# A change to a kernel

A Trainium2 kernel in raw Bass. Each change is traced through the code before it is run; then its result is given, and at the end why.

## The inputs

From the reference program:

~~~python
D_MODEL = 1024
BATCH = 1
SEQ = 256
DEPTH = 2
CONV_W = D_MODEL // 4
CONV_WIDTH = 31
DIFF_HEADS = 4
DIFF_HD = D_MODEL // 16
DIFF_VD = 2 * DIFF_HD
DN_HEADS = 4
DN_HD = D_MODEL // 16
DN_CONV = 5
DN_CHUNK = 64
Q_BLOCK = 128
ROPE_THETA = 10000.0
MIX_WIDTH = CONV_W + DIFF_HEADS * DIFF_VD + DN_HEADS * DN_HD
D_FF = 11 * D_MODEL // 4
N_EXPERTS = 8
TOP_K = 2
D_FF_EXPERT = 7 * D_MODEL // 2
N_DENSE = (DEPTH + 1) // 2
N_MOE = DEPTH // 2
DEEPNORM_ALPHA = (2 * DEPTH) ** 0.25
DEEPNORM_BETA = (8 * DEPTH) ** -0.25
LN_EPS = 1e-5
PROJ_SIZES = (2 * CONV_W,
              DIFF_HEADS * 2 * DIFF_HD,
              DIFF_HEADS * 2 * DIFF_HD,
              DIFF_HEADS * DIFF_VD,
              3 * DN_HEADS * DN_HD,
              DN_HEADS * DN_HD,
              2 * DN_HEADS,
              2 * DN_HEADS)
PROJ_DIM = sum(PROJ_SIZES)
DEPTH_2 = 1
GRID_W = 64
N_HEADS = 8
N_KV_HEADS = 2
HEAD_DIM = 64
GQA_GROUP = N_HEADS // N_KV_HEADS
LRU_BLOCKS = 8
LRU_C = 8.0
def setup_inputs(seed=0):
    out = dict(first_inputs(seed))
    for name, value in second_inputs(seed + 1).items():
        if name != "x":
            out[name + "_2"] = value
    return out
def setup_inputs(seed=0):
    import zlib
    import numpy as np
    out = dict(_drawn_inputs(seed))
    spreads = {}
    factors = {'conv_dw_b': 2.954,
     'conv_ln_g': 5.244,
     'conv_ln_b': 4.141,
     'diff_subln_g': 4.656,
     'dn_norm_g': 8.0,
     'norm1_g_2': 3.325,
     'q_norm_g_2': 25.804,
     'k_norm_g_2': 29.026,
     'ba_f_2': 64.0,
     'bx_f_2': 33.913,
     'ba_b_2': 64.0,
     'bx_b_2': 46.804,
     'norm2_g_2': 14.404,
     'up_conv_b_2': 29.499,
     'final_g_2': 7.941,
     'lru_conv_b_2': 7.78}
    for name, (base, spread) in spreads.items():
        noise = np.random.default_rng([zlib.crc32(name.encode()), seed]).standard_normal(out[name].shape)
        drawn = base * np.exp(spread * noise) if base else spread * noise
        out[name] = __import__('jax').numpy.asarray(drawn.astype(out[name].dtype))
    for name, factor in factors.items():
        out[name] = (out[name] * factor).astype(out[name].dtype)
    return out
~~~

## The kernel

This version passes the check below. Parts that the changes do not touch are left out, as marked.

~~~python
from contextlib import ExitStack
import numpy as np
import concourse.bass as bass
from concourse import mybir
F32 = mybir.dt.float32
F32R = mybir.dt.float32r
ALU = mybir.AluOpType
ACT = mybir.ActivationFunctionType
AX = mybir.AxisListType.X
D = 1024
DC = 8
SLOT = 4096
# ... lines 13 to 71 left out
    def __init__(self, sem, per, base=0):
        self.sem, self.per, self.base = sem, per, base
    def __call__(self, rnd=0, i=-1):
        return self.sem, self.base + rnd * self.per + (i + 1 if i >= 0 else self.per)
class Chain:
    def __init__(self, e, sem):
        self.e, self.sem, self.n = e, sem, 0
# ... lines 79 to 82 left out
    def until(self, n):
        self.e.wait_ge(self.sem, n)
    def wait(self, back=0):
        if self.n > back:
            self.e.wait_ge(self.sem, self.n - back)
class Banks:
# ... lines 89 to 93 left out
        for sem, v in self.emptied.pop(b, ()):
            self.e.wait_ge(sem, v)
        return b
    def until(self, b, *signals):
        self.emptied[b] = signals
# ... lines 99 to 119 left out
def bc(ap, shape):
    return ap.to_broadcast(shape)
# ... lines 122 to 148 left out
    out, use, n = [], 0, len(widths)
# ... lines 150 to 163 left out
ROOT = {n: i for i, n in enumerate([f"{n}{l}" for l in range(2) for n in ("ss", "ssq", "r8", "ln_a", "ln_b")] +
# ... lines 165 to 183 left out
def two_blocks(nc, a):
    ctx = ExitStack()
    with ctx:
# ... lines 187 to 194 left out
        bank = [ctx.enter_context(nc.psum_tensor(f"bank{i}", [128, 512], F32)) for i in range(8)]
# ... lines 196 to 235 left out
        id4 = bc(ident[:, None, :], [128, 4, 128])
        XTf = flat(XT)
        acc = view(XTf, 2, 1024)
        A = Views(arena)
        mixT = A(8, 256)
        dn, dnr, zs = A(6, 256), A(2, 768), A(2, 256)
        bz, gz, tmp = A(2, 8), A(2, 8), A(6, 16)
        kq, ss = A(4, 256), A(2, 8)
# ... lines 244 to 262 left out
        A = Views(arena)
        rw, lg, w8 = A(8, 8), A(2, 8), A(8, 2, 8)
        A = Views(arena)
# ... lines 266 to 270 left out
        TH = [A(4, 256), A(4, 256)]
# ... lines 272 to 297 left out
        dn_turn, dnr_act, dnr_dve = sig("dn_turn", 4), sig("dnr_act", 2), sig("dnr_dve", 2)
        sq_out, ss_out = sig("sq_out", 2), sig("ss_out", 1)
        q_rows, q_dve, q_act = sig("q_rows", 2), sig("q_dve", 1), sig("q_act", 1)
        kq_unit, kq_turn, kq_out = sig("kq_unit", 2), sig("kq_turn", 2), sig("kq_out", 2)
# ... lines 302 to 335 left out
        r_diff, r_sel, flag_out = later(cv_taps, 2, 1), later(cv_var, 2, 1), later(ss_out, 2, 1)
# ... lines 337 to 345 left out
        gelu_out, lru_i, lru_th = later(sg_out, 2, 2), later(eg_out, 2, 8), later(dnr_act, 2, 2)
        lru_a, lru_rt = later(kq_out, 2, 2), later(bz_copy, 2, 2)
        s2_exp, s2_aT, mix_att2 = later(s_exp, 2, 8), later(s_aT, 2, 8), later(mix_att, 2, 2)
        l_abs, l_out, kv2_out = later(g_abs, 2, 1), later(lam_out, 2, 1), later(gz_in, 2, 2)
        q2_rot, xc_out, lru_sq, mix_lru = later(rot_out, 2, 2), later(dn_conv, 2, 4), later(cx_out, 2, 2), later(cv_mid, 2, 1)
# ... lines 351 to 440 left out
        def pe(e):
# ... lines 442 to 464 left out
            def mixer_front(l):
# ... lines 466 to 500 left out
                for t in range(2):
                    e.wait_ge(*kq_unit(l, t))
                    turn(bank[5 + t], [dnr[:, t, tok(j)] for j in range(4)]).then_inc(kq_turn.sem)
            def mixer_attention(l, done):
                B = Banks(e, (4, 5, 6))
                at = MIX[l]
                def rows_in_parts(n, rows, taken):
                    e.wait_ge(*ring_in(n))
                    w = slot(n)
                    for t in range(2):
# ... lines 511 to 514 left out
                        B.until(b, taken[t](l))
                        yield
                def rotary():
                    yield
                    for t in range(2):
# ... lines 520 to 522 left out
                        for h in range(2):
                            b = B.take()
                            turn(bank[b], [qkr[:, t, tok(4 * h + j)] for j in range(4)]).then_inc(qk_turn.sem)
                            B.until(b, qk_out(l, 2 * t + h))
# ... lines 527 to 535 left out
                def scores(n):
# ... lines 537 to 544 left out
                    B.until(b, s_exp(l, n))
                def turn_mix(n):
                    b = B.take()
                    e.wait_ge(*s_mix(l, n))
                    turn(bank[b], [E[:, n % 2, tok(j)] for j in range(2)]).then_inc(s_turn.sem)
                    B.until(b, s_aT(l, n))
                def out(n):
                    h = n // 2
                    b = B.take()
                    e.wait_ge(*s_aT(l, n))
                    sums(bank[b][:, 0:128], [(aT[:, n % 2, tok(j)], vr[:, j, tok(h)]) for j in range(2)]).then_inc(att.sem)
                    B.until(b, att_y(l, n))
                for i in range(10):
                    if i < 8:
                        scores(i)
                    yield
                    if 1 <= i < 9:
                        turn_mix(i - 1)
                    yield
                    if i >= 2:
                        out(i - 2)
                    yield
                for _ in range(3):
                    yield
                for t in range(2):
                    b = B.take()
                    e.wait_ge(*y_norm(l, t))
                    turn(bank[b], [yr[:, t, tok(j)] for j in range(4)]).then_inc(y_turn.sem)
                    B.until(b, mix_att(l, t))
                    yield
                e.wait_ge(*mix_cv(l))
                e.wait_ge(*mix_att(l))
                for s in range(2):
                    e.wait_ge(*ring_in(at + 6 + s))
                    w = slot(at + 6 + s)
                    for t in range(2):
                        while s + t == 2 and "delta" not in done:
                            yield
                        b = 4 + 2 * s + t
                        for q in range(6):
                            e.matmul(bank[b][:, :], mixT[:, q, tok(t)], w[:, q, :], start=q == 0, stop=False)
                            if q % 3 == 2:
                                yield
            def mixer_conv(l):
                for _ in range(2):
                    yield
                e.wait_ge(*cv_taps(l))
                sums(bank[7][:, 0:256], [(C("mean256"), cc_[:, j, :]) for j in range(2)]).then_inc(cv_sum.sem)
                yield
                yield
                e.wait_ge(*cv_sq(l))
                sums(bank[7][:, 0:256], [(C("mean256"), sg[:, j, :]) for j in range(2)]).then_inc(cv_sum.sem)
                yield
                yield
                yield
                e.wait_ge(s_pw, 16 * (l + 1))
                e.wait_ge(*cv_silu(l))
                sums(bank[7][:, 0:256], [(pw[:, j, 0:128], cc_[:, j, :]) for j in range(2)])
# ... lines 603 to 608 stand in the diff
                    p = 64 * (h % 2)
                    return kq[p:p + 64, 2 + h // 2, tok(t)]
                def qT(h, t):
                    p = 64 * (h % 2)
                    return kq[p:p + 64, h // 2, tok(t)]
                def each(b, f, hs=range(4)):
                    last = None
                    for h in hs:
                        last = e.matmul(heads(b)[:, h, :], *f(h), start=True, stop=True)
                    return last
                def begin(step):
                    for dr in range(2):
                        i, t = 2 * step + dr, step if dr == 0 else 1 - step
                        G, tri, g4 = groups[l][i], C(f"tri{dr}"), gz[:, t, 4 * dr:4 * dr + 4]
                        b = B.take()
                        e.matmul(bank[b][:, 0:4], tri, g4, start=True, stop=True)
                        e.matmul(bank[b][:, 8:12], C("ones"), g4, start=True, stop=True).then_inc(g_sum.sem)
                        B.until(b, gl_out(l, i))
                        b = B.take()
                        each(b, lambda h: (bc(g4[:, h:h + 1], [128, 128]), tri)).then_inc(g_mat.sem)
                        B.until(b, dec_in(l, i))
                        yield
                def products(step):
                    for dr in range(2):
                        i, t = 2 * step + dr, step if dr == 0 else 1 - step
                        G = groups[l][i]
                        b = B.take()
                        each(b, lambda h: (kT(h, t), kT(h, t)), (0, 2)).then_inc(kk_even.sem)
                        e.wait_ge(*kk_even(l, i))
                        each(b, lambda h: (kT(h, t), kT(h, t)), (1, 3)).then_inc(kk_odd.sem)
                        B.until(b, kk_dec(l, i))
                        b = B.take()
                        b4 = bz[:, t, 4 * dr:4 * dr + 4]
                        each(b, lambda h: (bc(b4[:, h:h + 1], [128, 128]), ident)).then_inc(b_mat.sem)
                        B.until(b, L_out(l, i))
                        b = B.take()
                        each(b, lambda h: (kT(h, t), qT(h, t)), (0, 2)).then_inc(qk_even.sem)
                        e.wait_ge(*qk_even(l, i))
                        each(b, lambda h: (kT(h, t), qT(h, t)), (1, 3)).then_inc(qk_odd.sem)
                        B.until(b, Q_out(l, i))
                        yield
                def invert():
                    for k in range(LEVELS):
                        last = k == LEVELS - 1
                        for step in range(2):
                            for dr in range(2):
                                i = 2 * step + dr
                                G, n = groups[l][i], 4 * (k - 1) + i
                                b = B.take()
                                if k == 0:
                                    e.wait_ge(*masked(l, i))
                                    for h in range(4):
                                        ins = e.transpose(heads(b)[:, h, :], G.LM[:, h, :], ident)
                                    ins.then_inc(lm_turn.sem)
                                    B.until(b, inv_X0(l, i))
                                else:
                                    e.wait_ge(*(X_out(l, n - 4) if k > 1 else inv_X0(l, i)))
                                    each(b, lambda h: (G.LT[:, h, :], G.X[:, h, :])).then_inc(inv_P.sem)
                                    B.until(b, P_out(l, n))
# ... lines 668 to 670 left out
                        for step in range(2):
                            for dr in range(2):
# ... lines 673 to 681 left out
                                B.until(b, X_out(l, n))
# ... lines 683 to 685 left out
                        for step in range(2):
                            for dr in range(2):
# ... lines 688 to 693 left out
                                B.until(b, XT_out(l, n))
# ... lines 695 to 697 left out
                def solved():
                    for i in range(4):
# ... lines 700 to 706 left out
                        B.until(b, u_out(l, i))
                        if i > 1:
                            b = B.take()
                            each(b, lambda h: (pair(G.Rk, h // 2), G.XT[:, h, :])).then_inc(w_mm.sem)
                            B.until(b, w_out(l, i - 2))
                        if i % 2:
                            yield
                def state(step):
                    if step == 1:
                        for dr in range(2):
# ... lines 717 to 723 left out
                            B.until(b, v_out(l, dr))
                        yield
                    for dr in range(2):
# ... lines 727 to 735 left out
                        B.until(b, o_out(l, i))
# ... lines 737 to 741 left out
                        B.until(b, st_out(l, i))
# ... lines 743 to 755 left out
                for t in range(2):
# ... lines 757 to 759 left out
                    B.until(b, mix_dn(l, t))
# ... lines 761 to 964 left out
            def third_front():
# ... lines 966 to 973 left out
                def lru(dr, js):
                    for j in js:
# ... lines 976 to 981 left out
                        B.until(b, lru_i(0, 4 * dr + j))
# ... lines 983 to 990 left out
                n = IN2_AT + 3
                e.wait_ge(*ring_in(n))
                w = slot(n)
                for j in js:
                    o = bank[j // 2][:, 256 * (j % 2):256 * (j % 2) + 256]
                    sums(o, cols_of(w, j)[0:4], stop=False)
                    yield
                    ins = sums(o, cols_of(w, j)[4:8], start=False)
                    if j % 2:
                        ins.then_inc(gate_mm.sem)
                    yield
            def third_turns():
                for t in range(2):
                    e.wait_ge(*q2_rot(0, t))
                    turn(bank[2 + 2 * t], [qk[:, t, tok(j)] for j in range(4)]).then_inc(q2_turn.sem)
                    turn(bank[3 + 2 * t], [qk[:, t, 512 + 128 * j:640 + 128 * j] for j in range(2)]).then_inc(q2_turn.sem)
            def third_lru():
                e.wait_ge(*mix_lru(0))
                e.wait_ge(*gelu_out(0))
                for s in range(2):
                    e.wait_ge(*ring_in(OUT2_AT + s))
                    w = slot(OUT2_AT + s)
                    for t in range(2):
                        for q in range(4):
                            e.matmul(bank[2 * s + t][:, :], mixT2[:, 4 + q, tok(t)], w[:, 4 + q, :], start=q == 0, stop=False)
                            if q % 2:
                                yield
            def third_attention(gates, rest):
                B = Banks(e, (6, 7, 4, 5))
                def scores(n):
                    h, t = n // 2, n % 2
                    b = B.take()
                    for m in range(2):
                        p = 64 * m
                        if m:
                            e.wait_ge(*score2(0, 2 * n))
                        e.matmul(bank[b][:, 256 * m:256 * m + 256], qT2[p:p + 64, h, tok(t)], kT2[p:p + 64, h // 2, :],
                                 start=True, stop=True).then_inc(score2.sem)
                    B.until(b, s2_exp(0, n))
                def turn_s(n):
                    b = B.take()
                    e.wait_ge(*s2_exp(0, n))
                    turn(bank[b], [E2[:, n % 3, tok(j)] for j in range(4)]).then_inc(s2_turn.sem)
                    B.until(b, s2_aT(0, n))
                def out(n):
                    g, k = n // 4, n % 2
                    b = B.take()
                    e.wait_ge(*s2_aT(0, n))
                    for m in range(2):
                        ins = sums(bank[b][:, 64 * m:64 * m + 64],
                                   [(aT2[:, k, 256 * m + 128 * j:256 * m + 128 * j + 128], vr2[:, j, 64 * g:64 * g + 64])
                                    for j in range(2)])
                    ins.then_inc(att2.sem)
                    B.until(b, att2_y(0, n))
# ... lines 1045 to 1051 stand in the diff
                        if i > 6:
# ... lines 1053 to 1059 stand in the diff
                    e.wait_ge(*att2_y(0, 6 + t))
                    turn(bank[b], [yo[:, t, tok(j)] for j in range(4)]).then_inc(y2_turn.sem)
                    next(rest, None)
            def third():
                third_front()
                e.wait_ge(*q2_out(0))
                for _ in third_gates((0, 1)):
                    pass
                e.wait_ge(*kv2_out(0))
                e.wait_ge(*lru_i(0))
                third_turns()
                gates, rest = third_gates((2, 3)), third_lru()
                next(gates)
                e.wait_ge(*q2_T(0))
                third_attention(gates, rest)
                for _ in rest:
                    pass
                e.wait_ge(*mix_att2(0))
                project_out(2, mixT2, (0, 1, 2, 3), OUT2_AT)
            def last_feed():
                turn_split(HN2, 1, lambda t, h: [rms_out(1, 2 * t + h)])
                up, npair = Banks(e, (0, 1, 2, 3)), FF2 // 256
                for i, (kind, k, _, _) in enumerate(last_ff):
                    p = FF2_P + i
                    hi, lo = take_piece(p)
                    q = k % 2
                    if kind == "d":
                        e.wait_ge(*up_l(k))
                        for c in range(2):
                            for t in range(2):
                                for n in range(2):
                                    ins = three(bank[4 + 2 * t + n][:, :], e_th[q][:, 2 * c + t, :], e_tl[q][:, 2 * c + t, :],
                                                hi[:, 1024 * c + 512 * n:1024 * c + 512 * n + 512],
                                                lo[:, 1024 * c + 512 * n:1024 * c + 512 * n + 512],
                                                k == 0 and c == 0, k == npair - 1 and c == 1)
                    else:
                        b = up.take()
                        h3, l3 = view(hi[:, :], 8, 256), view(lo[:, :], 8, 256)
                        for f in range(2):
                            for c in range(8):
                                ins = three(bank[b][:, 256 * f:256 * f + 256], h3[:, c, tok(f)], l3[:, c, tok(f)],
                                            xh2[:, :, c, :], xl2[:, :, c, :], c == 0, c == 7)
                        up.until(b, up_conv(k, 0 if kind == "g" else 1))
                    ins.then_inc(piece.sem)
            e.wait_ge(s_x, 16)
            e.wait_ge(s_id, 16)
            turn_rows(X, 0, lambda t, h: [])
            mixer(0)
            keep_up(4, 0)
            turn_split(X, 0, lambda t, h: [ln_out(0, t + 2 * h)])
            gated(FF0_UNITS, FF0_P, 0, 2)
            keep_up(7, 0)
            turn_rows(X, 1, lambda t, h: [ln_out(1, t + 2 * h)])
            mixer(1)
# ... lines 1114 to 1122 left out
        def dve(e):
            ch = Chain(e, s_dch)
            def tt(out, x, y, op):
                return e.tensor_tensor(out, x, y, op)
# ... lines 1127 to 1217 left out
            def conv_taps(l, js, srcs):
                m = len(js)
                for k in (0, 1, 3, 4):
                    for i, j in enumerate(js):
                        if k == 0:
                            e.wait_ge(*dn_mid(l, j | 1))
                        else:
                            ch.wait(m - 1 - (i if k == 4 else 0))
                        ins = tap(dn[:, j, :], srcs[i], col(f"dw{l}", 5 * j + k), k - 2)
                        if k == 4:
                            ins.then_inc(dn_conv.sem)
                        else:
                            ch(ins)
            def conv_rows(l):
                at = [0, 0]
                for j in range(2):
                    e.wait_ge(*cx_out(l, j))
                    at[j] = ch(ts(cc_[:, j, :], cx[:, j, :], col(f"cw{l}", 31 * j + 15), col(f"cb{l}", j), ALU.mult, ALU.add))
                taps = [k for k in range(31) if k != 15]
                for i, k in enumerate(taps):
                    for j in range(2):
                        ch.until(at[j])
                        ins = tap(cc_[:, j, :], cx[:, j, :], col(f"cw{l}", 31 * j + k), k - 15)
                        if i < 29 or j == 0:
                            at[j] = ch(ins)
                        else:
                            ins.then_inc(cv_taps.sem)
                    yield
            def mixer_front(l):
                rows_left = conv_rows(l)
                def put_in(n):
                    for _ in range(n):
                        next(rows_left, None)
                for j in range(2):
                    e.wait_ge(*sg_out(l, j))
                    tt(cx[:, j, :], bank[5][:, 256 * j:256 * j + 256], sg[:, j, :], ALU.mult).then_inc(cx_out.sem)
                put_in(12)
                conv_taps(l, range(4), [bank[j // 2][:, 256 * (j % 2):256 * (j % 2) + 256] for j in range(4)])
                conv_taps(l, range(4, 6), [bank[2][:, 256 * j:256 * j + 256] for j in range(2)])
                put_in(4)
                if l == 0:
                    e.wait_ge(s_rows, 16)
                for t in range(2):
                    e.wait_ge(*bz_copy(l, t))
                    tt(gz[:, t, :], bank[3 + t][:, 264:272], row(f"dtb{l}"), ALU.add).then_inc(gz_in.sem)
                T = [tmp[:, k, :] for k in range(6)]
                e.wait_ge(*gz_in(l))
                stt(T[0], gzf, -1.0, gzf, ALU.mult, ALU.max).then_inc(g_abs.sem)
                e.wait_ge(*g_exp(l))
                log1p_small(T[0], T[1], tmpf[:, 32:80], 16)
                ch(ts(T[1], gzf, 0.0, None, ALU.max))
                ch.wait()
                ch(tt(T[0], T[0], T[1], ALU.add))
                ch.wait()
# ... lines 1272 to 1278 stand in the diff
                for t in range(2):
                    e.wait_ge(*sq_out(l, t))
                    ch(e.tensor_reduce(ss[:, t, :], sq[:, t, :].rearrange("p (h d) -> p h d", d=64), AX, ALU.add))
                ch.wait()
                n = ROOT[f"ss{l}"]
# ... lines 1284 to 1296 stand in the diff
                ch.wait()
                e.tensor_reduce(lv[:, 0:2], lt.rearrange("p (a b) -> p a b", b=64), AX, ALU.add).then_inc(lam_in.sem)
                ch(ts(gs, row(f"sub{l}"), 1.0 - LAM0[l], None, ALU.mult))
                e.wait_ge(*lam_exp(l))
                ch(tt(lv[:, 4:5], lv[:, 3:4], lv[:, 2:3], ALU.subtract))
                ch.wait()
                ts(lv[:, 4:5], lv[:, 4:5], -LAM0[l], None, ALU.add).then_inc(lam_out.sem)
                put_in(31)
            def mixer_attention(l):
                def rotary():
                    yield
                    for t in range(2):
                        if t:
                            yield
                        x3 = qkr[:, t, :].rearrange("p (g d) -> p g d", d=64)
                        r3 = flat(E).rearrange("p (g d) -> p g d", d=64)
                        cc = bc(C("c1")[:, None, 64 * t:64 * t + 64], [128, 16, 64])
                        e.wait_ge(*rot_mul(l, t))
                        ch(tt(x3, x3, cc, ALU.mult))
                        ch.wait()
                        tt(x3, x3, r3, ALU.add).then_inc(rot_out.sem)
                yield
                e.wait_ge(*k_rows(l, 0))
                e.tensor_copy(qkr[:, 0, 512:1024], bank[4][:, :]).then_inc(k_dve.sem)
                yield
                yield
                yield
                r = rotary()
                next(r, None)
                yield
                next(r, None)
                e.wait_ge(*v_rows(l, 0))
                e.tensor_copy(vr[:, 0, :], bank[6][:, :]).then_inc(v_dve.sem)
                yield
                next(r, None)
                yield
                next(r, None)
                yield
                def scores(n):
                    s8 = sm[:, n % 2, :]
                    b = att_bank["score", n]
                    e.wait_ge(*score(l, 2 * n + 1))
                    ch(e.tensor_reduce(s8[:, 0:2], bank[b][:, :].rearrange("p (m k) -> p m k", m=2), AX, ALU.max))
                    ch.wait()
                    ts(s8[:, 2:4], s8[:, 0:2], -0.125, None, ALU.mult).then_inc(s_max.sem)
                def mix(n):
                    e2, s8 = E[:, n % 2, :], sm[:, n % 2, :]
                    e.wait_ge(*s_exp(l, n))
                    ch(e.reciprocal(s8[:, 6:8], s8[:, 4:6]))
                    ch.wait()
                    ch(ts(e2[:, 0:256], e2[:, 0:256], s8[:, 6:7], None, ALU.mult))
                    e.wait_ge(*lam_out(l))
                    ch(tt(s8[:, 7:8], s8[:, 7:8], lv[:, 4:5], ALU.mult))
                    ch.wait()
                    stt(e2[:, 0:256], e2[:, 256:512], s8[:, 7:8], e2[:, 0:256], ALU.mult, ALU.add).then_inc(s_mix.sem)
# ... lines 1352 to 1395 left out
            def mixer_delta(l):
# ... lines 1397 to 1433 left out
                def invert():
                    for k in range(LEVELS):
                        last = k == LEVELS - 1
                        for step in range(2):
                            for dr in range(2):
# ... lines 1439 to 1444 left out
                                else:
                                    e.wait_ge(*inv_P(l, 4 * (k - 1) + i))
                                    tt(G.P, heads(b), bc(C(f"m{dr}{k}")[:, None, :], [128, 4, 128]), ALU.mult).then_inc(P_out.sem)
# ... lines 1448 to 1533 left out
                for t in range(2):
                    o3 = oac[:, t, :].rearrange("p (h d) -> p h d", d=64)
                    ch(tt(o3, o3, bc(r8[:, 4 * t:4 * t + 4][:, :, None], [128, 4, 64]), ALU.mult))
                    ch.wait()
                    ch(tt(o3, o3, bc(row(f"dng{l}")[:, None, :], [128, 4, 64]), ALU.mult))
# ... lines 1539 to 1602 left out
            def router():
# ... lines 1604 to 1606 left out
                def first_of(src, mx, out):
                    ch(e.tensor_reduce(mx, src, AX, ALU.max))
                    ch.wait()
                    ch(tt(W[0], src, bc(mx, one), ALU.is_equal))
# ... lines 1611 to 1633 left out
                ch(tt(W[2], W[2], bc(both, one), ALU.mult))
                ch.wait()
                ch(tt(W[3], W[3], bc(part, one), ALU.mult))
# ... lines 1637 to 1736 left out
            def third_front():
# ... lines 1738 to 1750 left out
                for n, g in enumerate((row("qg"), row("kg"))):
                    ch(tt(cos[n], c2, bc(g[:, None, :], [128, 2, 64]), ALU.mult))
                    for i in range(4):
                        o = 16 * (i ^ 1)
                        ch(tt(sin[n][:, :, 16 * i:16 * i + 16], s2[:, :, 16 * i:16 * i + 16],
                              bc(g[:, o:o + 16][:, None, :], [128, 2, 16]), ALU.mult))
# ... lines 1757 to 1762 left out
                                ch.wait(1 - (i if k == 3 else 0))
                            ins = tap(xc[:, j, :], bank[4 + j // 2][:, 256 * (j % 2):256 * (j % 2) + 256], col("lw", 4 * j + k), k - 2)
                            if k == 3:
                                ins.then_inc(xc_out.sem)
                            else:
                                ch(ins)
                def turned_by(x, r, n, shape, table):
                    for i in range(4):
                        o = 16 * (i ^ 1)
                        ch(tt(r[..., 16 * i:16 * i + 16], x[..., o:o + 16], table(sin[n][:, :, 16 * i:16 * i + 16], shape + [16]), ALU.mult))
                    ch.wait()
                    ch(tt(x, x, table(cos[n], shape + [64]), ALU.mult))
                    ch.wait()
                    ch(tt(x, x, r, ALU.add))
                for t in range(2):
                    x, r = (view(v[:, t, 0:512], 8, 64) for v in (qk, rot))
                    e.wait_ge(*q2_out(0, t))
                    ch.wait()
                    ch(tt(r, x, x, ALU.mult))
                    ch.wait()
                    ch(e.tensor_reduce(ss20[:, 8 * t:8 * t + 8], r, AX, ALU.add))
                    ch.wait()
                    turned_by(x, r, 0, [128, 8], lambda v, s: bc(v[:, t, None, :], s))
                x, r = (v.rearrange("p t (g d) -> p t g d", g=2) for v in (kraw, rotk))
                for t in range(2):
                    e.wait_ge(*kv2_rows(0, t))
                    ch(e.tensor_copy(kraw[:, t, :], bank[2 + t][:, 0:128]))
                ch.wait()
                ch(tt(flat(rotk), flat(kraw), flat(kraw), ALU.mult))
                ch.wait()
                ch(e.tensor_reduce(ss20[:, 16:20], view(flat(rotk), 4, 64), AX, ALU.add))
                ch.wait()
                n = ROOT["ss2"]
                ask_root(n, ss20, ss20, 1 / 64, 1e-6)
                turned_by(x, r, 1, [128, 2, 2], lambda v, s: bc(v[:, :, None, :], s))
                for t in range(2):
                    e.tensor_copy(vr2[:, t, :], bank[2 + t][:, 128:256]).then_inc(kv2_out.sem)
                newton(n, ss20)
                ch(ts(ss20[:, 0:16], ss20[:, 0:16], 0.125, None, ALU.mult))
                ch.wait()
                for t in range(2):
                    x = view(qk[:, t, 0:512], 8, 64)
                    ch(tt(x, x, bc(ss20[:, 8 * t:8 * t + 8][:, :, None], [128, 8, 64]), ALU.mult))
                    for g in range(2):
                        ins = tt(view(qk[:, t, 512 + 128 * g:640 + 128 * g], 2, 64),
                                 bc(kraw[:, t, 64 * g:64 * g + 64][:, None, :], [128, 2, 64]),
                                 bc(ss20[:, 16 + 2 * t + g:17 + 2 * t + g][:, :, None], [128, 2, 64]), ALU.mult)
                    ins.then_inc(q2_rot.sem)
            def third_lru():
                for dr in range(2):
                    th, H = TH[dr], hs[dr]
                    e.wait_ge(*turned(3))
                    e.wait_ge(*lru_a(0, dr))
                    n = ch(tt(H, LA[dr], LA[dr], ALU.mult))
# ... lines 1817 to 1823 stand in the diff
                    ch(e.memset(TH[dr][:, :, at:at + 1], 1.0))
                    ch.wait()
                    e.wait_ge(*lru_ix(0, 4 * dr + 3))
                    n = ch(tt(II[dr], II[dr], TH[dr], ALU.mult))
                    yield
                    ch.until(n)
                    for j in range(4):
                        if dr == 0:
                            n = ch(e.tensor_tensor_scan(hs[0][:, j, :], LA[0][:, j, :], II[0][:, j, :], 0.0, ALU.mult, ALU.add))
                        else:
                            n = ch(e.tensor_tensor_scan(hs[1][:, j, ::-1], LA[1][:, j, ::-1], II[1][:, j, ::-1], 0.0,
                                                        ALU.mult, ALU.add))
                        if j == 1:
                            yield
                ch.until(n)
                n = ch(tt(hs[0], hs[0], hs[1], ALU.add))
                yield
                ch.until(n)
                e.wait_ge(*gelu_out(0))
                tt(mixT2[:, 4:8, :], hs[0], gy, ALU.mult).then_inc(mix_lru.sem)
            def third_attention():
                def scores(n):
                    s8 = sm2[:, n % 4, :]
                    e.wait_ge(*score2(0, 2 * n + 1))
                    ch(e.tensor_reduce(s8[:, 0:2], bank[att2_bank["score", n]][:, :].rearrange("p (m k) -> p m k", m=2), AX, ALU.max))
                    ch.wait()
                    ts(s8[:, 2:4], s8[:, 0:2], -1.0, None, ALU.mult).then_inc(s2_max.sem)
                def turn_s(n):
                    s8 = sm2[:, n % 4, :]
                    e.wait_ge(*s2_exp(0, n))
                    e.reciprocal(s8[:, 6:8], s8[:, 4:6]).then_inc(s2_sum.sem)
                def out(n):
                    h, t = n // 2, n % 2
                    s8 = sm2[:, n % 4, :]
                    e.wait_ge(*att2(0, n))
                    e.wait_ge(*s2_sum(0, n))
                    tt(view(yo[:, t, tok(h)], 2, 64), view(bank[att2_bank["out", n]][:, 0:128], 2, 64),
                       bc(s8[:, 6:8][:, :, None], [128, 2, 64]), ALU.mult).then_inc(att2_y.sem)
                for i in range(11):
                    if i < 8:
                        scores(i)
                    yield
                    if 2 <= i < 10:
                        turn_s(i - 2)
                    if i >= 3:
                        out(i - 3)
            def last_feed():
                npair = FF2 // 256
                rms_rows(1, [HN2[:, t, :] for t in range(2)], gain, (0, 1))
                turn_split(1)
                for i, (kind, k, _, _) in enumerate(last_ff):
                    q = k % 2
                    if i + 2 < len(last_ff):
                        split_rest(FF2_P + i + 2, 6)
# ... lines 1878 to 1928 left out
        def act(e):
            def copy(out, x):
                return e.activation(out, x, ACT.Copy)
            def f(out, x, fn, bias=0.0, scale=1.0):
                return e.activation(out, x, fn, bias=bias, scale=scale)
            def give_root(n, v):
# ... lines 1935 to 1939 left out
                f(y, v, ACT.Sqrt).then_inc(root_out.sem)
# ... lines 1941 to 1946 left out
            def rms_rows(rnd, done):
                f(newt[:, 1, 23:24], ident[:, 0:1], ACT.Sqrt)
# ... lines 1949 to 1953 left out
            def mixer_front(l):
# ... lines 1955 to 1976 left out
                for t in range(2):
                    e.wait_ge(*dn_turn(l, 2 * t))
                    copy(dnr[:, t, 0:512], bank[(7, 1)[t]][:, :]).then_inc(dnr_act.sem)
                give_root(ROOT[f"ss{l}"], ss)
# ... lines 1981 to 2048 left out
            def mixer_conv(l):
# ... lines 2050 to 2052 left out
                f(cx[:, 0, :], cx[:, 0, :], ACT.Sqrt).then_inc(cv_root.sem)
# ... lines 2054 to 2210 left out
                    with e.If(v):
                        expert(ex, 2)
                    with e.Else():
                        expert(ex, 1)
            def third_front():
                e.wait_ge(*l_abs(0))
                f(lm2, lm2, ACT.Exp, 0.0, -1.0).then_inc(l_exp.sem)
                for j in range(4):
                    e.wait_ge(*xr_mm(0, j // 2))
                    f(xc[:, j, :], bank[4 + j // 2][:, 256 * (j % 2):256 * (j % 2) + 256], ACT.Identity, col("lb", j),
                      col("lw", 4 * j + 2)).then_inc(xc_mid.sem)
                def gates(dr, js):
                    for j in js:
                        i = 4 * dr + j
                        b = bank[(6, 7, 4, 5)[j]]
                        e.wait_ge(*lru_mm(0, i))
                        f(LA[dr][:, j, :], b[:, 0:256], ACT.Sigmoid, col(("baf", "bab")[dr], j))
                        f(II[dr][:, j, :], b[:, 256:512], ACT.Sigmoid, col(("bxf", "bxb")[dr], j)).then_inc(lru_i.sem)
                def tanh(dr):
                    e.wait_ge(*lru_i(0, 4 * dr + 3))
                    for j in range(4):
                        ins = f(TH[dr][:, j, :], LA[dr][:, j, :], ACT.Tanh, 0.0, ls[:, 4 * dr + j:4 * dr + j + 1])
                    ins.then_inc(lru_th.sem)
                for t in range(2):
                    e.wait_ge(*q2_rows(0, t))
                    copy(qk[:, t, 0:512], bank[t][:, :]).then_inc(q2_out.sem)
                    gates(0, (2 * t, 2 * t + 1))
                e.wait_ge(*l_out(0))
                tanh(0)
                gates(1, range(4))
                tanh(1)
                give_root(ROOT["ss2"], ss20)
                e.wait_ge(*lru_th(0))
                for dr in range(2):
                    for j in range(4):
                        ins = f(LA[dr][:, j, :], LA[dr][:, j, :], ACT.Exp, 0.0, ls[:, 4 * dr + j:4 * dr + j + 1])
                    ins.then_inc(lru_a.sem)
                for t in range(2):
                    e.wait_ge(*q2_turn(0, 2 * t))
                    copy(qT2[:, :, tok(t)], view(bank[2 + 2 * t][:, :], 4, 128)).then_inc(q2_T.sem)
                    e.wait_ge(*q2_turn(0, 2 * t + 1))
                    copy(kT2[:, :, tok(t)], view(bank[3 + 2 * t][:, 0:256], 2, 128)).then_inc(q2_T.sem)
            def third_attention():
                def scores(n):
                    e2, s8, b = E2[:, n % 3, :], sm2[:, n % 4, :], bank[att2_bank["score", n]]
                    e.wait_ge(*s2_max(0, n))
                    if n > 2:
                        e.wait_ge(*s2_turn(0, n - 3))
                    for m in range(2):
                        ins = e.activation(e2[:, 256 * m:256 * m + 256], b[:, 256 * m:256 * m + 256], ACT.Exp,
                                           bias=s8[:, 2 + m:3 + m], scale=1.0, accum_out=s8[:, 4 + m:5 + m])
                    ins.then_inc(s2_exp.sem)
                def turn_s(n):
                    e.wait_ge(*s2_turn(0, n))
# ... lines 2265 to 2280 stand in the diff
                for t in range(2):
                    e.wait_ge(*y2_turn(0, t))
                    copy(mixT2[:, 0:4, tok(t)], view(bank[att2_bank["y", t]][:, :], 4, 128)).then_inc(mix_att2.sem)
            def last_feed():
                e.wait_ge(*mix_lru(0))
                split_round(FF2_P)
                split_round(FF2_P + 1)
                rms_rows(1, lambda t: x_sum(4, 2 * t + 1))
                turn_split(1)
                for i, (kind, k, _, _) in enumerate(last_ff):
                    q = k % 2
                    if i + 2 < len(last_ff):
                        split_round(FF2_P + i + 2)
                    if kind == "d":
                        continue
                    b = bank[up_bank(kind, k)]
                    dst = e_h[q][:, :] if kind == "g" else e_y[:, half(q)]
                    c0 = 2 * k + (0 if kind == "g" else FF2 // 128)
                    e.wait_ge(*piece(FF2_P + i))
                    if k > 1:
                        e.wait_ge(*up_l(k - 2))
                    for j in range(2):
                        ins = f(dst[:, 256 * j:256 * j + 256], b[:, 256 * j:256 * j + 256], ACT.Identity, col("ub", c0 + j),
                                col("uw", 3 * (c0 + j) + 1))
                    ins.then_inc(up_mid.sem)
                    if kind == "g":
                        e.wait_ge(*up_conv(k, 0))
                        f(dst, dst, ACT.Gelu_apprx_tanh).then_inc(up_gelu.sem)
                    else:
                        e.wait_ge(*up_mul(k))
                        if k > 1:
                            e.wait_ge(*piece(FF2_P + last_ff.index(("d", k - 2, FF2_AT + 3 * ((k - 2) // 2) + 2, k % 2))))
                        copy(e_th[q][:, :, :], view(e_h[q][:, :], 4, 128)).then_inc(up_h.sem)
                rms_rows(2, lambda t: x_sum(5, 2 * t + 1))
            turn_rows(0)
            e.wait_ge(s_cols, 16)
            e.wait_ge(s_rows, 16)
            mixer(0)
            layer_norm(0)
            turn_split(0)
            gated(FF0_UNITS, FF0_P, 0, 2, MOE_P)
            layer_norm(1)
            turn_rows(1)
            mixer(1)
            layer_norm(2)
            turn_rows(2)
            router()
            experts()
            layer_norm(3)
            rms_rows(0, lambda t: ln_out(3, 2 + t))
            turn_rows(3)
            third_front()
            third_attention()
            last_feed()
        def pool(e):
            def tt(out, x, y, op):
                return e.tensor_tensor(out, x, y, op)
            def mixer_front(l):
                for t in range(2):
                    u = dnr[:, t, 0:512]
                    e.wait_ge(*dnr_act(l, t))
                    tt(sq[:, t, :], u, u, ALU.mult).then_inc(sq_out.sem)
            def mixer_attention(l):
                def rotary():
                    r3 = flat(E).rearrange("p (g d) -> p g d", d=64)
                    e.wait_ge(*ss_out(l))
                    for t in range(2):
                        x3 = qkr[:, t, :].rearrange("p (g d) -> p g d", d=64)
                        s_a = bc(C("s1")[:, None, 64 * t:64 * t + 32], [128, 16, 32])
                        s_b = bc(C("s1")[:, None, 64 * t + 32:64 * t + 64], [128, 16, 32])
                        e.wait_ge(*(q_act(l) if t else q_dve(l)))
# ... lines 2352 to 2368 left out
            def mixer_delta(l):
                def by(out, x, s4):
                    return tt(out, x, bc(s4[:, :, None], [128, 4, 64]), ALU.mult)
                def products(step):
                    for dr in range(2):
# ... lines 2374 to 2376 left out
                        tt(G.LM, G.LT, bc(C(f"m{1 - dr}0")[:, None, :], [128, 4, 128]), ALU.mult).then_inc(masked.sem)
# ... lines 2378 to 2382 left out
                def scaled():
                    for i in range(4):
                        step, dr = i // 2, i % 2
                        G, t = groups[l][i], step if dr == 0 else 1 - step
                        k3 = dnr[:, t, 256:512].rearrange("p (h d) -> p h d", d=64)
                        v3 = dnr[:, t, 512:768].rearrange("p (h d) -> p h d", d=64)
# ... lines 2389 to 2405 left out
            def mixer(l):
# ... lines 2407 to 2410 left out
                e.wait_ge(*kq_unit(l))
# ... lines 2412 to 2545 left out
~~~

## The check

Each version is built for the chip and then run in the instruction-level simulator with its race detector on. The run must end, and the outputs must be finite and agree with the reference within bounds. A version can fail by a data race, a semaphore race, a deadlock, NaN or inf, wrong values, a read of memory that it has not written, or a refusal by the build. The simulator fills memory that was never written with NaN and refuses most reads of bytes that still belong to an earlier tile.

## Change 1, to the kernel above

~~~diff
--- before.py
+++ after.py
@@ -603,6 +603,7 @@
                 sums(bank[7][:, 256:512], [(pw[:, j, 128:256], cc_[:, j, :]) for j in range(2)]).then_inc(cv_sum.sem)
             def mixer_delta(l, done):
                 B = Banks(e, (0, 1, 2, 3))
+                B.until(3, q_dve(l))
                 def heads(b):
                     return view(bank[b][:, :], 4, 128)
                 def kT(h, t):
@@ -1045,7 +1046,7 @@
                 for i in range(11):
                     if i < 8:
                         scores(i)
-                        if i in (2, 3, 5):
+                        if i < 3:
                             next(gates, None)
                     if 2 <= i < 10:
                         turn_s(i - 2)
@@ -1053,7 +1054,7 @@
                             next(rest, None)
                     if i >= 3:
                         out(i - 3)
-                        if i > 6:
+                        if i > 5:
                             next(rest, None)
                 for t in range(2):
                     b = B.take()
@@ -1272,7 +1273,6 @@
                 for t in range(2):
                     ins = stt(gz[:, t, :], T[0][:, 8 * t:8 * t + 8], -1.0, T[5][:, 0:8], ALU.mult, ALU.mult)
                 ins.then_inc(gz_out.sem)
-                put_in(4)
                 for t in range(2):
                     e.wait_ge(*dn_turn(l, 2 * t + 1))
                     e.tensor_copy(dnr[:, t, 512:768], bank[2 * t][:, 0:256]).then_inc(dnr_dve.sem)
@@ -1284,13 +1284,13 @@
                 ask_root(n, ss, ss, 1e-6)
                 newton(n, ss)
                 ts(ss[:, :, 0:4], ss[:, :, 0:4], 0.125, None, ALU.mult).then_inc(ss_out.sem)
+                e.wait_ge(*ss_out(l))
+                e.wait_ge(*dnr_act(l))
+                for t in range(2):
+                    q3 = dnr[:, t, 0:512].rearrange("p (h d) -> p h d", d=64)
+                    tt(q3, q3, bc(ss[:, t, :][:, :, None], [128, 8, 64]), ALU.mult).then_inc(kq_unit.sem)
                 e.wait_ge(*q_rows(l, 0))
                 e.tensor_copy(qkr[:, 0, 0:512], bank[3][:, :]).then_inc(q_dve.sem)
-                e.wait_ge(*ss_out(l))
-                e.wait_ge(*dnr_act(l))
-                for t in range(2):
-                    q3 = dnr[:, t, 0:512].rearrange("p (h d) -> p h d", d=64)
-                    tt(q3, q3, bc(ss[:, t, :][:, :, None], [128, 8, 64]), ALU.mult).then_inc(kq_unit.sem)
                 dl = row(f"dlam{l}")
                 ch(tt(lt[:, 0:64], dl[:, 0:64], dl[:, 64:128], ALU.mult))
                 ch(tt(lt[:, 64:128], dl[:, 128:192], dl[:, 192:256], ALU.mult))
@@ -1817,7 +1817,6 @@
                     ch.until(n)
                     stt(th, H, 1.0, th, ALU.add, ALU.mult).then_inc(lru_sq.sem)
                 yield
-                yield
                 for dr in range(2):
                     at = 0 if dr == 0 else 255
                     e.wait_ge(*lru_rt(0, dr))
@@ -2265,16 +2264,15 @@
                     if n > 1:
                         e.wait_ge(*att2(0, n - 2))
                     copy(aT2[:, n % 2, :], bank[att2_bank["turn", n]][:, :]).then_inc(s2_aT.sem)
+                for dr in range(2):
+                    e.wait_ge(*lru_sq(0, dr))
+                    f(TH[dr], TH[dr], ACT.Sqrt, 0.0, -1.0).then_inc(lru_rt.sem)
                 for i in range(11):
                     if i < 8:
                         scores(i)
-                    if i == 1:
-                        for dr in range(2):
-                            e.wait_ge(*lru_sq(0, dr))
-                            f(TH[dr], TH[dr], ACT.Sqrt, 0.0, -1.0).then_inc(lru_rt.sem)
                     if 2 <= i < 10:
                         turn_s(i - 2)
-                    if i == 5:
+                    if i == 4:
                         for j in (0, 2):
                             e.wait_ge(*gate_mm(0, j // 2))
                             f(gy[:, j:j + 2, :], view(bank[j // 2][:, :], 2, 256), ACT.Gelu_apprx_tanh).then_inc(gelu_out.sem)
~~~

### Trace

1. The diff, in order:
   - PE `mixer_delta`: new `B.until(3, q_dve(l))`, on bank 3.
   - PE `third_attention`: `next(gates)` moves from i in (2, 3, 5) to i < 3 (bank 1). The second `next(rest)` guard goes from i > 6 to i > 5 (banks 0 to 3).
   - DVE `mixer_front`: one `put_in(4)` goes. The two `kq_unit` multiplies now precede the `q_dve` copy out of bank 3.
   - DVE `third_lru`: one of two yields goes.
   - ACT `third_attention`: the two Sqrt on `TH` move ahead of the loop. The second Gelu pair moves from i == 5 to i == 4.

2. `put_in(4)`: does a conv tap get lost? `conv_rows` yields once per tap, 30 in all. The calls draw 12 + 4 before this point and then 31, so the old 12+4+4+31 exhausted it, and 12+4+31 = 47 still does. The last tap (i = 29, j = 1) still increments `cv_taps` once. Each tap waits on an absolute count, `ch.until(at[j])`, which moving it does not disturb. The statements around the gap do not feed each other: the `gz` stt, then the copies from banks 0 and 2 to `dnr[:, t, 512:768]`, each behind its own `dn_turn` wait.

3. `kq_unit` reorder: are inputs ready? The multiplies read `ss`, guarded by `e.wait_ge(*ss_out(l))`, and `dnr[:, t, 0:512]`, guarded by `dnr_act(l)`. Pool's reading of `dnr` into `sq` is finished, because DVE waited `sq_out(l, t)` before reducing. Both waits move with the block.

4. What did the old order give others? PE waits `kq_unit(l, t)` before the turns into banks 5 and 6. Formerly that count also covered the earlier DVE copy from bank 3, at least its issue. Now PE can pass `kq_unit` while DVE still reads bank 3. The PE users afterwards are attention (4, 5, 6, and at its end 7 too), conv (7) and delta (0, 1, 2, 3). In delta `begin(0)`, dr 0 takes two banks and dr 1 two more, the fourth being bank 3 if the order is as listed. `take` does `for sem, v in self.emptied.pop(b, ()): self.e.wait_ge(sem, v)`, so whichever take returns 3 first waits for `q_dve(l)`. The line runs at the start of the body, before any take. The overlap is closed.

5. Does that wait hang? `q_dve` has one increment a round, and its call gives base + l + 1, matching the single copy. DVE needs `q_rows(l, 0)`. In the passing order DVE needed `q_rows` before `kq_unit`, while PE waited for `kq_unit` at the end of its `mixer_front`; PE therefore issues the q rows before that wait. No cycle. Pool's rotary waits `q_dve` explicitly, and the later `k_dve` copy touches another half of `qkr`.

6. Gates on PE. `third_gates((2, 3))` has four yields: j=2 halves, j=3 halves. `third` draws one, and the loop draws three, now at i = 0, 1, 2. The fourth draw issues the last sums and `gate_mm` number 2. Bank 1 last held q rows, read by ACT under `q2_out(0)`, which `third` waited for. Attention uses 6, 7, 4, 5, so open accumulations in bank 1 meet no other `start` there; j=2's group closes before j=3's opens.

7. ACT Gelu at i == 4. It waits `gate_mm(0, 0)` and `(0, 1)`; PE issued both by i = 2. ACT reaches i = 4 after `s2_max(4)` and, in `turn_s(2)`, `s2_turn(2)` and `att2(0)`. PE issues S4, T2 and O0 by its i = 4 without needing Gelu. Could `gy` overlie something DVE still reads in its lru work? The view is left out. DVE's lru segments also move one round earlier, so an ordering through `s2_max(5)` becomes the matching one through `s2_max(4)` if the driver alternates them.

8. DVE `third_lru` now, by segments: 0 both `lru_sq`; 1 `lru_rt(0,0)` and multiply; 2 scans 0, 1; 3 scans 2, 3 and `lru_rt(0,1)`; 4 scans; 5 scans and add; 6 `mix_lru`. The interleaving driver is left out. Absolute `ch.until(n)` keeps multiply, scans and add in order on DVE whatever is interleaved.

9. Sqrt ahead of the loop: does ACT block DVE? ACT waits `lru_sq(0, 0)` and `(0, 1)` before scores(0). DVE's segment 0 needs `turned(3)`, given by PE's turns before `third`, and `lru_a`, given in ACT's earlier `third_front`. DVE scores(0), (1), (2) need PE only: S0, S1, S2 take banks 6, 7, 4 unheld. T0 in PE needs `s2_exp(0)`, and S3 takes bank 6, also behind it. A cycle would require segment 0 to come after DVE scores(3) or `turn_s(0)`; under plain alternation it comes in round 0. `TH` is disjoint from `E2`, since exps 0 and 1 formerly preceded these Sqrts. The Sqrt input wait is kept per dr.

10. `rest` at i = 6. PE, after S6, T4, O3, waits `mix_lru(0)` and `gelu_out(0)`. Takes: S0 6, S1 7, S2 4, T0 5, S3 6, T1 7, O0 4, S4 5, T2 6, O1 7, S5 4, T3 5, O2 6, S6 7, T4 4, O3 5. Under alternation DVE reaches `mix_lru` in round 6, after at most scores(6), turn_s(3), out(2). Those need `score2` of S6 and `att2(2)`, both issued by PE before it stops, and ACT's `s2_exp(3)`, which PE has already waited for at T3. ACT's Gelu came at its i = 4. All sides advance. Without the removed yield, `mix_lru` would have come in round 7.

11. Draws of `rest`: one at i=6, two each at 7, 8, 9, one at 10: eight, all eight yields. The `for _ in rest` loop finishes the rest. Banks 0 and 1 are rewritten only after `gelu_out`; banks 2 and 3 after `q2_T(0)` and `kv2_out(0)`. `mixT2[:, 4:8]` is behind `mix_lru`. Weight slots remain behind `ring_in`.

12. The riskiest new access is delta's write to bank 3 against the DVE copy, closed by `B.until(3, q_dve(l))`. The remaining doubt is the unseen lru/attention driver, on which the i = 6 wait and the early Sqrts lean. The printed lines support no fault; the forecast is a pass.

Verdict before the run: it passes the check (chance of passing: 85 in 100).

### Result

The version passed the check. It also gave the right result on a Trainium2 chip.

## Why change 1 passed

A near version failed with a data race:

~~~text
PsumBankConflict: PSUM bank conflict (core 0): PE WRITE(bank3) and the earlier DVE READ(bank3) both use PSUM bank 3, partitions 0-31, and nothing orders them: the earlier instruction is DVE instruction #103 and engine PE is only synchronized with DVE instructions through #102.
Prior Instruction I-21099 : DVE TensorCopy wait:S[s_q_rows]>=1 out=[dt.float32@b_arena_set:[[23808, 128], [1, 512]]] in=[dt.float32@bank3_set:[[512, 128], [1, 512]]]  update:S[s_q_dve]++1
[cut]
~~~

From that version to this one:

~~~diff
--- before.py
+++ after.py
@@ -604,4 +604,5 @@
             def mixer_delta(l, done):
                 B = Banks(e, (0, 1, 2, 3))
+                B.until(3, q_dve(l))
                 def heads(b):
                     return view(bank[b][:, :], 4, 128)
~~~

The change moves the DVE copy `e.tensor_copy(qkr[:, 0, 0:512], bank[3][:, :])` behind the two multiplies that increment `kq_unit`. PE waits for `kq_unit(l, t)` at the end of `mixer_front`. In the old order the copy stood before those increments, so that wait also ordered PE behind the read of bank 3. Now PE can pass it while the copy still runs, and `mixer_delta` hands out bank 3.

The line that keeps it right is `B.until(3, q_dve(l))`. It stands before any take, and the printed part of `take` waits on every signal that `emptied` holds for the bank it hands out, so the first PE write to bank 3 follows the copy's own increment.

The near version lacks only that line. Its message names PE WRITE(bank3) against the TensorCopy that waits on `s_q_rows` and updates `s_q_dve`. It says PE is synchronized only through DVE instruction #102, while the copy is #103; that #102 is the last `kq_unit` multiply is likely, from the code order.

The rule that decides it is in the message: two engines on one PSUM bank need an order. The Trainium skill's PSUM page agrees, by bank and quadrant, and says a collision gives an error and wrong data. The near version on a chip is not run; this version gave the right result there.

The trace in hindsight. Step 4 decided it: it found the order lost with the `kq_unit` reorder and the line that restores it.

Step 10 is false in "Without the removed yield, `mix_lru` would have come in round 7": round 7 belongs to the code with the yield kept; with it removed, segment 6 falls in round 6.

Step 11 is false in "The `for _ in rest` loop finishes the rest": the eighth draw, at i = 10, already passes the last matmul, and the first `next(rest, None)` of the y loop exhausts the generator, so nothing is left.

Step 1 is false in "The second Gelu pair moves": the printed loop over `j in (0, 2)` is the only Gelu pair in ACT's `third_attention`, and all of it moves.

Step 9's disjointness reason covers only slots 0 and 1 of the three in `E2`.

Steps 7 to 10 leaned on a left-out driver that alternates lru and attention, and step 5 on left-out q-row lines. The pass settles that neither hangs nor races in the simulator.

To carry over. When a PSUM read moves behind the increment that another engine waits for, check whether that wait was also what freed the bank, and look for a wait on the read's own semaphore, or on the increment of a later compute instruction of the reading engine, before the bank's next write.
